# A change to a kernel

A Trainium2 kernel in Tile. Each change is traced through the code before it is run; then its result is given, and at the end why.

## The reference

~~~python
import jax, jax.numpy as jnp
from jax import lax
import numpy as np
D_MODEL = 1024
BATCH = 1
SEQ = 1024
DEPTH = 1
D_MIX = D_MODEL
D_A = D_MIX // 2
D_B = D_MIX - D_A
N_HEADS_A = 4
HEAD_DIM_A = D_A // N_HEADS_A
CHUNK = 128
N_GROUPS_B = 4
GROUP_DIM_B = D_B // N_GROUPS_B
D_IN = 3 * D_A + 2 * D_B
EPS = 1e-6
kernel_name = "hybrid_gmlp_fnet_encoder_layer"
def rms_norm(x, g):
    xf = x.astype(jnp.float32)
    ms = jnp.mean(xf * xf, axis=-1, keepdims=True)
    return (xf * lax.rsqrt(ms + EPS)).astype(x.dtype) * g
def layer_norm(x, g, b):
    xf = x.astype(jnp.float32)
    mu = jnp.mean(xf, axis=-1, keepdims=True)
    var = jnp.mean(jnp.square(xf - mu), axis=-1, keepdims=True)
    return ((xf - mu) * lax.rsqrt(var + EPS)).astype(x.dtype) * g + b
def spatial_gating(u, v, w_s, b_s, ln_g, ln_b):
    bsz, s, _ = u.shape
    v = layer_norm(v, ln_g, ln_b)
    vc = v.reshape(bsz, s // CHUNK, CHUNK, N_HEADS_A, HEAD_DIM_A)
    mixed = jnp.einsum('hpq,bcqhd->bcphd', w_s, vc) + b_s.T[None, None, :, :, None]
    return u * mixed.reshape(bsz, s, D_A)
def fourier_mix(z, w_f, b_f):
    bsz, s, _ = z.shape
    zg = z.reshape(bsz, s, N_GROUPS_B, GROUP_DIM_B).astype(jnp.float32)
    f = jnp.fft.fftn(zg, axes=(1, 3), norm="ortho").real.astype(z.dtype)
    y = jnp.einsum('bsgc,gce->bsge', f, w_f) + b_f
    return y.reshape(bsz, s, D_B)
def setup_inputs(seed: int = 0) -> dict:
    key = jax.random.key(seed)
    ks = jax.random.split(key, 16)
    f32 = jnp.float32
    x = jax.random.normal(ks[0], (BATCH, SEQ, D_MODEL), f32)
    pre_g = 1.0 + 0.02 * jax.random.normal(ks[1], (DEPTH, D_MODEL), f32)
    post_g = 1.0 + 0.02 * jax.random.normal(ks[2], (DEPTH, D_MODEL), f32)
    w_in = jax.random.normal(ks[3], (DEPTH, D_MODEL, D_IN), f32) * D_MODEL ** -0.5
    ln_g = 1.0 + 0.02 * jax.random.normal(ks[4], (DEPTH, D_A), f32)
    ln_b = 0.02 * jax.random.normal(ks[5], (DEPTH, D_A), f32)
    w_s = jax.random.normal(ks[6], (DEPTH, N_HEADS_A, CHUNK, CHUNK), f32) * CHUNK ** -0.5
    b_s = 0.02 * jax.random.normal(ks[7], (DEPTH, N_HEADS_A, CHUNK), f32)
    w_f = jax.random.normal(ks[8], (DEPTH, N_GROUPS_B, GROUP_DIM_B, GROUP_DIM_B), f32) * GROUP_DIM_B ** -0.5
    b_f = 0.02 * jax.random.normal(ks[9], (DEPTH, N_GROUPS_B, GROUP_DIM_B), f32)
    w_out = jax.random.normal(ks[10], (DEPTH, D_MIX, D_MODEL), f32) * D_MIX ** -0.5
    return {"x": x, "pre_g": pre_g, "post_g": post_g, "w_in": w_in,
            "ln_g": ln_g, "ln_b": ln_b, "w_s": w_s, "b_s": b_s,
            "w_f": w_f, "b_f": b_f, "w_out": w_out}
def reference(x, pre_g, post_g, w_in, ln_g, ln_b, w_s, b_s, w_f, b_f, w_out):
    for l in range(DEPTH):
        h = rms_norm(x, pre_g[l])
        p = jnp.einsum('bsd,de->bse', h, w_in[l])
        u_a, v_a, g_a, z_b, g_b = jnp.split(
            p, [D_A, 2 * D_A, 3 * D_A, 3 * D_A + D_B], axis=-1)
        a = spatial_gating(jax.nn.gelu(u_a, approximate=False),
                           jax.nn.gelu(v_a, approximate=False),
                           w_s[l], b_s[l], ln_g[l], ln_b[l]) * jax.nn.silu(g_a)
        b = fourier_mix(z_b, w_f[l], b_f[l]) * jax.nn.silu(g_b)
        y = jnp.einsum('bse,ed->bsd', jnp.concatenate([a, b], axis=-1), w_out[l])
        x = x + rms_norm(y, post_g[l])
    return x
_first_inputs = setup_inputs
def setup_inputs(seed=0):
    import zlib
    import numpy as np
    out = dict(_first_inputs(seed))
    spreads = {}
    factors = {}
    for name, (base, spread) in spreads.items():
        noise = np.random.default_rng([zlib.crc32(name.encode()), seed]).standard_normal(out[name].shape)
        drawn = base * np.exp(spread * noise) if base else spread * noise
        out[name] = __import__('jax').numpy.asarray(drawn.astype(out[name].dtype))
    for name, factor in factors.items():
        out[name] = (out[name] * factor).astype(out[name].dtype)
    return out
_narrow_inputs = setup_inputs
def setup_inputs(seed=0):
    out = dict(_narrow_inputs(seed))
    wider = {'post_g': 4.42, 'ln_g': 7.21, 'ln_b': 6.11, 'b_s': 6.78, 'b_f': 4.28}
    for name, times in wider.items():
        mean = out[name].mean()
        out[name] = (mean + times * (out[name] - mean)).astype(out[name].dtype)
    return out
_drawn_inputs = setup_inputs
def setup_inputs(seed=0):
    import zlib
    import numpy as np
    out = dict(_drawn_inputs(seed))
    spreads = {}
    factors = {}
    for name, (base, spread) in spreads.items():
        noise = np.random.default_rng([zlib.crc32(name.encode()), seed]).standard_normal(out[name].shape)
        drawn = base * np.exp(spread * noise) if base else spread * noise
        out[name] = __import__('jax').numpy.asarray(drawn.astype(out[name].dtype))
    for name, factor in factors.items():
        out[name] = (out[name] * factor).astype(out[name].dtype)
    return out
~~~

## The kernel

This version passes the check below.

~~~python
from contextlib import ExitStack
import concourse.bass as bass
import concourse.tile as tile
from concourse import mybir
from concourse.masks import make_identity
from concourse._compat import with_exitstack
F32 = mybir.dt.float32
F32R = mybir.dt.float32r
AF = mybir.ActivationFunctionType
ALU = mybir.AluOpType
PE = mybir.EngineType.PE
P = 128
S = 1024
D = 1024
KT = D // P
EPS = 1e-6
WARM = 8
RSQRT2 = 0.7071067811865476
@with_exitstack
def encoder_layer_kernel(
    ctx: ExitStack,
    tc: tile.TileContext,
    x0: bass.AP,
    xT: bass.AP,
    x: bass.AP,
    w_nat: bass.AP,
    w_fea: bass.AP,
    w_out: bass.AP,
    w_sT: bass.AP,
    w_f: bass.AP,
    b_s: bass.AP,
    post_g: bass.AP,
    dft: bass.AP,
    out: bass.AP,
):
    nc = tc.nc
    big = ctx.enter_context(tc.tile_pool(name="big", bufs=1))
    con = ctx.enter_context(tc.tile_pool(name="con", bufs=1))
    sm = ctx.enter_context(tc.tile_pool(name="sm", bufs=4))
    ps = ctx.enter_context(tc.tile_pool(name="ps", bufs=8, space=bass.MemoryType.PSUM))
    NS = 36
    def slot(name, shape=(P, 1024), dt=F32):
        return big.tile(list(shape), dt, tag="S", name=name, bufs=NS)
    def tmp(name, shape=(P, 1024), dt=F32):
        return big.tile(list(shape), dt, tag="tmp", name=name, bufs=4)
    def raw_slot(name):
        return big.tile([P, 1024], F32, tag="raw", name=name, bufs=4)
    def bank(name):
        return ps.tile([P, 512], F32, tag="ps", name=name)
    def split(src, hi, lo, hi_on_act=True):
        if hi_on_act:
            nc.scalar.copy(hi, src)
        else:
            nc.vector.tensor_copy(hi, src)
        nc.vector.tensor_tensor(lo, src, hi.bitcast(F32), op=ALU.subtract)
    def mm3(o, lh, ll, rh, rl, start, stop):
        nc.tensor.matmul(o, lh, rh, start=start, stop=False)
        nc.tensor.matmul(o, lh, rl, start=False, stop=False)
        nc.tensor.matmul(o, ll, rh, start=False, stop=stop)
    head = big.tile([P, 20 + S], F32, tag="raw", name="head", bufs=4)
    wv0 = raw_slot("wv0")
    nc.sync.dma_start(head[:, 0:276], x0[:, 0:276])
    nc.sync.dma_start(wv0[:, 0:512], w_nat[1, 0])
    nc.sync.dma_start(head[:, 276:1044], x0[:, 276:1044])
    vec_sb = con.tile([P, 20], F32, name="vec_sb")
    nc.vector.tensor_copy(vec_sb, head[:, 0:20])
    pre_g, ln_g, b_f, ln_b = (vec_sb[:, a:b] for a, b in ((0, 8), (8, 12), (12, 16), (16, 20)))
    ones = con.tile([P, P], F32, name="ones")
    nc.vector.memset(ones, 1.0)
    ones_r = con.tile([P, P], F32R, name="ones_r")
    nc.scalar.copy(ones_r, ones)
    expo = con.tile([P, 8], F32, name="expo")
    nc.gpsimd.memset(expo, -0.5)
    eps = con.tile([P, 1], F32, name="eps")
    nc.gpsimd.memset(eps, EPS)
    ident = con.tile([P, P], F32, name="ident")
    make_identity(nc, ident)
    def rsqrt(dst, src):
        nc.gpsimd.tensor_tensor(dst, src, expo[:, 0:src.shape[1]], op=ALU.pow)
    pe_order = tc.manual_schedule(engines={PE})
    ctx.enter_context(pe_order)
    warm = bank("warm")
    for i in range(WARM):
        nc.tensor.matmul(warm[:, 0:P], ones, ones, start=True, stop=True)
    halves = [slice(0, 512), slice(512, 1024)]
    hh, hl, wv = [], [], []
    sq = tmp("sq")
    xs = {}
    def square(kt):
        if kt == 0:
            nc.scalar.activation(sq, xs[kt], AF.Square)
        else:
            sq1 = tmp(f"sq{kt}")
            nc.scalar.activation(sq1, xs[kt], AF.Square)
            nc.vector.tensor_tensor(sq, sq, sq1, op=ALU.add)
    for kt in range(KT):
        if kt == 0:
            xr, pg = head[:, 20:1044], head[:, 0:1]
        else:
            xr = raw_slot(f"xr{kt}")
            nc.sync.dma_start(xr, xT[kt - 1])
            pg = pre_g[:, kt:kt + 1]
        if kt % 2 == 0:
            wr = wv0 if kt == 0 else raw_slot(f"wv{kt}")
            wv.append((slot(f"wvh{kt}", (P, 2, 512), F32R), slot(f"wvl{kt}", (P, 2, 512), F32R)))
        wrv = wr.rearrange("p (k n) -> p k n", k=2)[:, kt % 2]
        wh, wl = (t[:, kt % 2] for t in wv[-1])
        if kt > 0:
            nc.sync.dma_start(wrv, w_nat[1, kt])
        h = slot(f"hh{kt}", dt=F32R)
        l = slot(f"hl{kt}", dt=F32R)
        hh.append(h)
        hl.append(l)
        if kt == 0:
            split(wrv, wh, wl, hi_on_act=False)
        for sl in ([slice(0, 256), slice(256, 640), slice(640, 1024)] if kt == 0 else [slice(0, 1024)]):
            nc.scalar.activation(h[:, sl], xr[:, sl], AF.Copy, scale=pg)
            nc.vector.scalar_tensor_tensor(l[:, sl], xr[:, sl], pg, h[:, sl].bitcast(F32), op0=ALU.mult, op1=ALU.subtract)
        if kt > 0:
            split(wrv, wh, wl)
        if kt > 0:
            square(kt - 1)
        xs[kt] = xr
    square(KT - 1)
    sqh = tmp("sqh", dt=F32R)
    sql = tmp("sql", dt=F32R)
    split(sq, sqh, sql)
    def tok(t, t1):
        return t[:, t1::8]
    def chunk(t, c):
        return t[:, c * P:(c + 1) * P]
    def row_sum(o, hi, lo, sl):
        nc.tensor.matmul(o, ones_r, hi[:, sl], start=True, stop=False)
        nc.tensor.matmul(o, ones_r, lo[:, sl], start=False, stop=True)
    rcol = con.tile([P, 16], F32, name="rcol")
    msq = con.tile([P, 8], F32, name="msq")
    R = con.tile([P, S], F32, name="R")
    Rq = [sm.tile([P, 512], F32, tag="t", name=f"Rq{i}", bufs=4) for i in range(2)]
    def stat_rows(i):
        prow = bank(f"prow{i}")
        row_sum(prow, sqh, sql, halves[i])
        nc.scalar.copy(Rq[i], prow)
    def diagonal(o, t, scale):
        nc.vector.scalar_tensor_tensor(sm.tile([P, P], F32, name="junk", bufs=2), t, scale, ident, op0=ALU.mult, op1=ALU.mult, accum_out=o)
    def stat_finish():
        for i in range(8):
            diagonal(msq[:, i:i + 1], chunk(Rq[i // 4], i % 4), 1.0 / D)
        nc.vector.tensor_scalar_add(msq, msq, EPS)
        rsqrt(rcol[:, 0:8], msq)
    def rstd_row():
        for i, sl in enumerate(halves):
            r = R[:, sl]
            nc.scalar.activation(r, Rq[i], AF.Sqrt, bias=eps, scale=1.0 / D)
            nc.vector.reciprocal(r, r)
            t = sm.tile([P, 512], F32, tag="t", name=f"newton{i}", bufs=4)
            nc.vector.tensor_tensor(t, r, r, op=ALU.mult)
            nc.vector.scalar_tensor_tensor(t, Rq[i], D * EPS, t, op0=ALU.add, op1=ALU.mult)
            nc.vector.tensor_scalar(t, t, -0.5 / D, 1.5, op0=ALU.mult, op1=ALU.add)
            nc.vector.tensor_tensor(r, r, t, op=ALU.mult)
        for i in range(8):
            diagonal(rcol[:, 8 + i:9 + i], tok(R, i), 1.0)
    v = []
    def v_finish(c, pv):
        if c % 2 == 0:
            v.append(slot(f"v{c}", (P, 2, 512)))
        vt = v[-1][:, c % 2]
        nc.scalar.activation(vt, pv, AF.Gelu, scale=rcol[:, c:c + 1])
        st = sm.tile([P, 6], F32, name="st")
        nc.vector.bn_stats(st, vt)
        mv = sm.tile([P, 2], F32, name="mv")
        nc.vector.bn_aggr(mv, st)
        ve = sm.tile([P, 1], F32, name="ve")
        nc.vector.tensor_scalar_add(ve, mv[:, 1:2], EPS)
        rs = sm.tile([P, 1], F32, name="rs")
        rsqrt(rs, ve)
        nc.vector.tensor_scalar(vt, vt, mv[:, 0:1], rs, op0=ALU.subtract, op1=ALU.mult)
    def v_step(pv, c, kt):
        wh, wl = (t[:, kt % 2] for t in wv[kt // 2])
        mm3(pv, chunk(hh[kt], c), chunk(hl[kt], c), wh, wl, kt == 0, kt == KT - 1)
    def load_pair(src, name):
        wr = raw_slot(f"{name}r")
        nc.sync.dma_start(wr.rearrange("p (k n) -> p k n", k=2), src.rearrange("k p n -> p k n"))
        wh = slot(f"{name}h", (P, 2, 512), F32R)
        wl = slot(f"{name}l", (P, 2, 512), F32R)
        split(wr.rearrange("p (k n) -> p k n", k=2), wh, wl)
        return wh, wl
    ws_sb = con.tile([P, 512], F32, name="ws_sb")
    Tb = con.tile([P, 512], F32, name="Tb")
    cs_sb = con.tile([P, 2, P], F32, name="cs_sb")
    wf_sb = con.tile([P, 512], F32, name="wf_sb")
    def z_gather(t1):
        g = [tmp(f"zg{t1}{i}", (P, 2, 4, P), F32R) for i in range(2)]
        for kt in range(KT):
            o = g[kt // 4][:, :, kt % 4]
            (nc.vector.tensor_copy if t1 not in (2, 3) else nc.scalar.copy)(o[:, 0], tok(hh[kt].bitcast(F32), t1))
            nc.scalar.copy(o[:, 1], tok(hl[kt].bitcast(F32), t1))
        return g
    def const_load():
        nc.sync.dma_start(ws_sb, w_sT)
        nc.sync.dma_start(Tb, b_s.broadcast_to([P, 512]))
        nc.sync.dma_start(cs_sb, dft[:, 1040:1296].rearrange("p (a b) -> p a b", a=2))
        nc.sync.dma_start(wf_sb, w_f)
    pvs = [bank(f"pv{c}") for c in range(7)]
    for cs in (range(2), range(2, 5), range(5, 7)):
        for term in range(3):
            for c in cs:
                nc.tensor.matmul(pvs[c], chunk((hl if term == 2 else hh)[0], c), wv[0][term == 1][:, 0], start=term == 0, stop=False)
    for kt in range(1, KT):
        for c in range(7):
            v_step(pvs[c], c, kt)
            if kt == KT - 1:
                v_finish(c, pvs[c])
            if (kt, c) in ((5, 6), (6, 2)):
                stat_rows(kt - 5)
        if kt == 6:
            stat_finish()
            wz = [load_pair(w_nat[0, 2 * i:2 * i + 2], f"wz{i}") for i in range(4)]
            zg = [z_gather(t1) for t1 in range(2)]
            const_load()
            rstd_row()
    pv = bank("pv7")
    for kt in range(KT):
        v_step(pv, 7, kt)
    v_finish(7, pv)
    def feature_load(f):
        wr = raw_slot(f"wf{f}r")
        nc.sync.dma_start(wr, w_fea[f])
        wh = slot(f"wf{f}h", dt=F32R)
        wl = slot(f"wf{f}l", dt=F32R)
        split(wr, wh, wl)
        return wh, wl
    z = []
    def z_block(t1):
        pz = bank(f"pz{t1}")
        for kt in range(KT):
            wh, wl = (t[:, kt % 2] for t in wz[kt // 2])
            mm3(pz, zg[t1][kt // 4][:, 0, kt % 4], zg[t1][kt // 4][:, 1, kt % 4], wh, wl, kt == 0, kt == KT - 1)
        if t1 < 6:
            zg.append(z_gather(t1 + 2))
        if t1 % 2 == 0:
            z.append(slot(f"z{t1}", (P, 2, 512)))
        nc.scalar.activation(z[-1][:, t1 % 2], pz, AF.Copy, scale=rcol[:, 8 + t1:9 + t1])
    Z = []
    def dft_group(g):
        H = tmp(f"H{g}", (P, 8, 130))
        for j in range(4):
            ph = bank(f"ph{g}{j}")
            for i, t1 in enumerate((j, j + 4)):
                nc.tensor.matmul(ph[:, i * 130:(i + 1) * 130], z[t1 // 2][:, t1 % 2, g * P:(g + 1) * P], dft_sb[:, t1 * 130:(t1 + 1) * 130], start=i == 0, stop=i == 1, skip_group_check=True)
            nc.scalar.copy(H[:, j::4, :], ph[:, 0:260].rearrange("p (i n) -> p i n", i=2))
        T = tmp(f"T{g}", (P, 8, 130))
        nc.vector.tensor_tensor(T[:, 4:8], H[:, 0:4], H[:, 4:8], op=ALU.add)
        nc.vector.tensor_tensor(H[:, 4:8], H[:, 0:4], H[:, 4:8], op=ALU.subtract)
        nc.vector.tensor_tensor(T[:, 0:2], T[:, 4:6], T[:, 6:8], op=ALU.add)
        nc.vector.tensor_tensor(T[:, 2:4], T[:, 4:6], T[:, 6:8], op=ALU.subtract)
        Zg = slot(f"Z{g}", (P, 2, 8, 65))
        def ri(t):
            return t.rearrange("p (r k) -> p r k", r=2)
        def zz(a, b):
            if a <= b:
                flat = Zg.rearrange("p r k n -> p (r k) n")
                return flat[:, a:a + 8 + (b - a) + 1:8 + (b - a), :]
            flat = Zg.rearrange("p r k n -> p (r k) n")
            return flat[:, a:b + 8 + 1:8 + b - a, :]
        def tt(o, a, b, op):
            nc.vector.tensor_tensor(o, a, b, op=op)
        c0, d0, c1, d1 = (ri(T[:, i]) for i in range(4))
        b0, b1, b2, b3 = (ri(H[:, 4 + i]) for i in range(4))
        p_, m_, ep, em = (ri(T[:, 4 + i]) for i in range(4))
        tt(zz(0, 0), c0, d0, ALU.add)
        tt(zz(4, 4), c0, d0, ALU.subtract)
        tt(zz(2, 6), c1, d1[:, ::-1], ALU.add)
        tt(zz(6, 2), c1, d1[:, ::-1], ALU.subtract)
        tt(p_, b1, b3, ALU.add)
        tt(m_, b1, b3, ALU.subtract)
        tt(ep, b0, b2[:, ::-1], ALU.add)
        tt(em, b0, b2[:, ::-1], ALU.subtract)
        np_, nm = c0, c1
        tt(np_, m_, p_[:, ::-1], ALU.add)
        tt(nm, m_, p_[:, ::-1], ALU.subtract)
        def stt(o, n, c, e):
            nc.vector.scalar_tensor_tensor(o, n, c, e, op0=ALU.mult, op1=ALU.add)
        stt(zz(1, 7), np_, RSQRT2, ep)
        stt(zz(5, 3), np_, -RSQRT2, ep)
        stt(zz(7, 1), nm, RSQRT2, em)
        stt(zz(3, 5), nm, -RSQRT2, em)
        Z.append(Zg)
    cw = {}
    def channel_dft():
        cwh = slot("cwh", (P, 2, 512), F32R)
        cwl = slot("cwl", (P, 2, 512), F32R)
        for i in range(2):
            pc = bank(f"pc{i}")
            mm3(pc, csh[:, i], csl[:, i], wfh, wfl, True, True)
            split(pc, cwh[:, i], cwl[:, i])
            cw[i] = (cwh[:, i], cwl[:, i])
    def gate_bias():
        pt = bank("pt")
        row_sum(pt, wss[:, 0], wss[:, 1], slice(0, 512))
        for hd in range(4):
            sl = slice(hd * P, (hd + 1) * P)
            nc.vector.scalar_tensor_tensor(Tb[:, sl], pt[:, sl], ln_b[:, hd:hd + 1], Tb[:, sl], op0=ALU.mult, op1=ALU.add)
    for t1 in range(8):
        z_block(t1)
        if t1 == 1:
            wss = slot("wss", (P, 2, 512), F32R)
            split(ws_sb, wss[:, 0], wss[:, 1])
            wq = [feature_load(0)]
        elif t1 == 3:
            gate_bias()
        elif t1 == 5:
            wq.append(feature_load(1))
    dft_sb = tmp("dft_sb", (P, 1040))
    nc.sync.dma_start(dft_sb, dft[:, 0:1040])
    def feature_tile(f, epilogue, between=None):
        wh, wl = wq[f]
        for half, sl in enumerate(halves):
            pf = bank(f"pf{f}{half}")
            for kt in range(KT):
                ks = slice(kt * P, (kt + 1) * P)
                mm3(pf, wh[:, ks], wl[:, ks], hh[kt][:, sl], hl[kt][:, sl], kt == 0, kt == KT - 1)
            if between and half == 0:
                between()
            epilogue(half, sl, pf)
        if f + 2 < 12:
            wq.append(feature_load(f + 2))
    Bf = []
    def fourier_group(g):
        Bg = slot(f"B{g}", (P, 8, P))
        Bf.append(Bg)
        gs = slice(g * P, (g + 1) * P)
        zs = Z[g]
        for half in range(2):
            pp = bank(f"pp{g}{half}")
            pq = bank(f"pq{g}{half}")
            for o, r in ((pp, 0), (pq, 1)):
                zh, zl = (t[:, r, half * 4:half * 4 + 4, :] for t in zs)
                mm3(o[:, 0:260], cw[r][0][:, gs], cw[r][1][:, gs], zh, zl, True, True)
            pb = sm.tile([P, 4, 65], F32, name="pb", bufs=2)
            nc.scalar.activation(pb.rearrange("p k n -> p (k n)"), pp[:, 0:260], AF.Identity, bias=b_f[:, g:g + 1])
            qv = pq[:, 0:260].rearrange("p (k n) -> p k n", k=4)
            nc.vector.tensor_tensor(Bg[:, half * 4:half * 4 + 4, 0:65], pb, qv, op=ALU.add)
            lo = 4 - half * 4
            rev = Bg[:, lo:lo + 4, 127:64:-1][:, ::-1, :]
            nc.vector.tensor_tensor(rev, pb[:, :, 1:64], qv[:, :, 1:64], op=ALU.subtract)
    A = {}
    def gate_head(hd):
        A[hd] = slot(f"A{hd}")
        hs = slice(hd * P, (hd + 1) * P)
        tb = Tb[:, hs].unsqueeze(1).broadcast_to([P, 4, P])
        for half, sl in enumerate(halves):
            pg = bank(f"pg{hd}{half}")
            for i in range(4):
                c = half * 4 + i
                nc.tensor.matmul(pg[:, i * P:(i + 1) * P], v[c // 2][:, c % 2, hs], ws_sb[:, hs], start=i == 0, stop=i == 3, skip_group_check=True)
            nc.vector.scalar_tensor_tensor(A[hd][:, sl].rearrange("p (c n) -> p c n", c=4), pg.rearrange("p (c n) -> p c n", c=4), ln_g[:, hd:hd + 1], tb, op0=ALU.mult, op1=ALU.add)
    mh, ml = [], []
    def scaled(pf, sl, func):
        t = sm.tile([P, 512], F32, tag="t", name="t", bufs=4)
        nc.vector.tensor_tensor(t, pf, R[:, sl], op=ALU.mult)
        nc.scalar.activation(t, t, func)
        return t
    def u_epilogue(f):
        def run(half, sl, pf):
            t = scaled(pf, sl, AF.Gelu)
            nc.vector.tensor_tensor(A[f][:, sl], A[f][:, sl], t, op=ALU.mult)
        return run
    def g_epilogue(f, src):
        m0 = slot(f"mh{f}", dt=F32R)
        m1 = slot(f"ml{f}", dt=F32R)
        mh.append(m0)
        ml.append(m1)
        def run(half, sl, pf):
            t = scaled(pf, sl, AF.Silu)
            nc.vector.tensor_tensor(t, t, src[:, sl], op=ALU.mult)
            split(t, m0[:, sl], m1[:, sl])
        return run
    for f in range(4):
        feature_tile(f, u_epilogue(f), lambda: gate_head(f))
        dft_group(f)
        if f == 1:
            wfs = slot("wfs", (P, 2, 512), F32R)
            css = slot("css", (P, 2, 2, P), F32R)
            wfh, wfl, csh, csl = wfs[:, 0], wfs[:, 1], css[:, 0], css[:, 1]
            split(wf_sb, wfh, wfl)
            split(cs_sb, csh, csl)
    channel_dft()
    for f in range(4, 8):
        zs = tmp(f"Zh{f - 4}", (P, 2, 8, 65), F32R), tmp(f"Zl{f - 4}", (P, 2, 8, 65), F32R)
        split(Z[f - 4], *zs)
        Z[f - 4] = zs
        feature_tile(f, g_epilogue(f - 4, A[f - 4]))
        fourier_group(f - 4)
    woh, wol = [[], []], [[], []]
    def out_load(half, i):
        wr = raw_slot(f"wo{half}{i}")
        wrv = wr.rearrange("p (k n) -> p k n", k=2)
        nc.sync.dma_start(wrv, w_out[2 * i:2 * i + 2, :, half * 512:(half + 1) * 512].rearrange("k p n -> p k n"))
        wh = slot(f"wo{half}{i}h", (P, 2, 512), F32R)
        wl = slot(f"wo{half}{i}l", (P, 2, 512), F32R)
        split(wrv, wh, wl)
        woh[half].append(wh)
        wol[half].append(wl)
    for f in range(8, 12):
        feature_tile(f, g_epilogue(f - 4, Bf[f - 8].rearrange("p k n -> p (k n)")))
        out_load(0, f - 8)
    for i in range(4):
        out_load(1, i)
    pg_sb = tmp("pg_sb")
    nc.sync.dma_start(pg_sb, post_g.broadcast_to([P, D]))
    nc.vector.tensor_scalar_mul(pg_sb, pg_sb, float(D) ** 0.5)
    x_t = x.rearrange("(c p) d -> c p d", c=8)
    out_t = out.rearrange("(c p) d -> c p d", c=8)
    xin, yt, ssq = {}, {}, {}
    def x_load(i):
        xin[i] = raw_slot(f"x{i}")
        nc.sync.dma_start(xin[i], x_t[i])
    def y_part(i, j, lo, hi):
        w = hi - lo
        half, a = lo // 512, lo % 512
        py = bank(f"py{i}{j}")[:, 0:w]
        ss = slice(i * P, (i + 1) * P)
        for e in range(8):
            mm3(py, mh[e][:, ss], ml[e][:, ss], woh[half][e // 2][:, e % 2, a:a + w], wol[half][e // 2][:, e % 2, a:a + w], e == 0, e == 7)
        if j == 0:
            ssq[i] = sm.tile([P, 4], F32, name="ssq")
            yt[i] = tmp(f"y{i}")
        jk = sm.tile([P, 512], F32, name="jk", bufs=2)
        nc.scalar.activation(jk[:, 0:w], py, AF.Square, accum_out=ssq[i][:, j:j + 1])
        return py
    def y_scale(i, py, lo, hi):
        nc.vector.tensor_tensor(yt[i][:, lo:hi], py, pg_sb[:, lo:hi], op=ALU.mult)
    def y_tile(i, parts, outs):
        n = len(parts)
        part = sm.tile([P, 1], F32, name="part")
        rs = sm.tile([P, 1], F32, name="rsy")
        for j, (lo, hi) in enumerate(parts):
            py = y_part(i, j, lo, hi)
            if j < n - 1:
                y_scale(i, py, lo, hi)
                prev = D * EPS if j == 0 else part
                nc.vector.tensor_scalar_add(part, ssq[i][:, j:j + 1], prev)
            yield
        nc.vector.tensor_tensor(part, ssq[i][:, n - 1:n], part, op=ALU.add)
        rsqrt(rs, part)
        y_scale(i, py, lo, hi)
        for lo, hi in outs:
            nc.vector.scalar_tensor_tensor(yt[i][:, lo:hi], yt[i][:, lo:hi], rs, xin[i][:, lo:hi], op0=ALU.mult, op1=ALU.add)
            nc.sync.dma_start(out_t[i][:, lo:hi], yt[i][:, lo:hi])
        yield
    parts = [(0, 512), (512, 1024)]
    for i in range(3):
        x_load(i)
    first = [y_tile(i, parts, [(0, D)]) for i in range(2)]
    for _ in range(3):
        for g in first:
            next(g)
    for i in range(2, 8):
        if i > 2:
            x_load(i)
        last = i == 7
        for _ in y_tile(i, [(0, 512), (512, 768), (768, 1024)] if last else parts, parts if last else [(0, D)]):
            pass
def _dft_consts():
    import numpy as np
    t2, t1, k2 = np.arange(128)[:, None, None], np.arange(8)[None, :, None], np.arange(65)[None, None, :]
    a = 2 * np.pi * ((k2 * (8 * t2 + t1)) % 1024) / 1024
    m = np.stack([np.cos(a), -np.sin(a)], axis=2).reshape(128, 1040)
    c = np.arange(128)
    b = 2 * np.pi * ((c[:, None] * c[None, :]) % 128) / 128
    n = 1.0 / np.sqrt(1024.0 * 128.0)
    return np.concatenate([m, n * np.cos(b), n * np.sin(b)], axis=1).astype(np.float32)
def kernel(**inputs):
    import numpy as np
    import concourse.bacc as _bacc
    from concourse.bass_utils import run_bass_kernel_spmd as _run
    a = {k: np.asarray(v) for k, v in inputs.items()}
    x = a["x"][0]
    w = a["w_in"][0]
    u, v, ga, z, gb = (w[:, i * 512:(i + 1) * 512] for i in range(5))
    fea = np.concatenate([u, ga, gb], axis=1).reshape(8, 128, 12, 128).transpose(2, 1, 0, 3).reshape(12, 128, 1024)
    arrays = {
        "x0": np.concatenate([a["pre_g"].reshape(8, 128).T, a["ln_g"].reshape(4, 128).T, a["b_f"].reshape(4, 128).T, a["ln_b"].reshape(4, 128).T, x.T[0:128]], axis=1),
        "xT": x.T[128:].reshape(7, 128, 1024),
        "x": x,
        "w_nat": np.stack([z.reshape(8, 128, 512), v.reshape(8, 128, 512)]),
        "w_fea": fea,
        "w_out": a["w_out"][0].reshape(8, 128, 1024),
        "w_sT": a["w_s"][0].transpose(2, 0, 1).reshape(128, 512),
        "w_f": a["w_f"][0].transpose(1, 0, 2).reshape(128, 512),
        "b_s": a["b_s"].reshape(1, 512),
        "post_g": a["post_g"].reshape(1, 1024),
        "dft": _dft_consts(),
    }
    arrays = {f"in_{k}": np.ascontiguousarray(v) for k, v in arrays.items()}
    nc = _bacc.Bacc("TRN2", target_bir_lowering=False, num_devices=1)
    args = {k[3:]: nc.dram_tensor(k, v.shape, mybir.dt.from_np(v.dtype), kind="ExternalInput").ap() for k, v in arrays.items()}
    args["out"] = nc.dram_tensor("out_0", (S, D), F32, kind="ExternalOutput").ap()
    with tile.TileContext(nc) as tc:
        encoder_layer_kernel(tc, **args)
    r = _run(nc, [arrays], core_ids=[0])
    return r.results[0]["out_0"].reshape(1, S, D)
~~~

## The check

Each version is built for the chip and then run in the instruction-level simulator with its race detector on. The run must end, and the outputs must be finite and agree with the reference within bounds. A version can fail by a data race, a semaphore race, a deadlock, NaN or inf, wrong values, a read of memory that it has not written, or a refusal by the build. The simulator fills memory that was never written with NaN and refuses most reads of bytes that still belong to an earlier tile. Tile gives a tile its slot at its first write; tiles of one tag take their slots in the order in which the code first writes them, while other ready work may be reordered; a deadlock over slots is found when the kernel is built.

## Change 1, to the kernel above

~~~diff
--- before.py
+++ after.py
@@ -38,11 +38,11 @@
     con = ctx.enter_context(tc.tile_pool(name="con", bufs=1))
     sm = ctx.enter_context(tc.tile_pool(name="sm", bufs=4))
     ps = ctx.enter_context(tc.tile_pool(name="ps", bufs=8, space=bass.MemoryType.PSUM))
-    NS = 36
+    NS = 35
     def slot(name, shape=(P, 1024), dt=F32):
         return big.tile(list(shape), dt, tag="S", name=name, bufs=NS)
     def tmp(name, shape=(P, 1024), dt=F32):
-        return big.tile(list(shape), dt, tag="tmp", name=name, bufs=4)
+        return big.tile(list(shape), dt, tag="tmp", name=name, bufs=6)
     def raw_slot(name):
         return big.tile([P, 1024], F32, tag="raw", name=name, bufs=4)
     def bank(name):
@@ -125,14 +125,12 @@
     sqh = tmp("sqh", dt=F32R)
     sql = tmp("sql", dt=F32R)
     split(sq, sqh, sql)
-    def tok(t, t1):
-        return t[:, t1::8]
     def chunk(t, c):
         return t[:, c * P:(c + 1) * P]
     def row_sum(o, hi, lo, sl):
         nc.tensor.matmul(o, ones_r, hi[:, sl], start=True, stop=False)
         nc.tensor.matmul(o, ones_r, lo[:, sl], start=False, stop=True)
-    rcol = con.tile([P, 16], F32, name="rcol")
+    rcol = con.tile([P, 8], F32, name="rcol")
     msq = con.tile([P, 8], F32, name="msq")
     R = con.tile([P, S], F32, name="R")
     Rq = [sm.tile([P, 512], F32, tag="t", name=f"Rq{i}", bufs=4) for i in range(2)]
@@ -146,7 +144,7 @@
         for i in range(8):
             diagonal(msq[:, i:i + 1], chunk(Rq[i // 4], i % 4), 1.0 / D)
         nc.vector.tensor_scalar_add(msq, msq, EPS)
-        rsqrt(rcol[:, 0:8], msq)
+        rsqrt(rcol, msq)
     def rstd_row():
         for i, sl in enumerate(halves):
             r = R[:, sl]
@@ -157,8 +155,6 @@
             nc.vector.scalar_tensor_tensor(t, Rq[i], D * EPS, t, op0=ALU.add, op1=ALU.mult)
             nc.vector.tensor_scalar(t, t, -0.5 / D, 1.5, op0=ALU.mult, op1=ALU.add)
             nc.vector.tensor_tensor(r, r, t, op=ALU.mult)
-        for i in range(8):
-            diagonal(rcol[:, 8 + i:9 + i], tok(R, i), 1.0)
     v = []
     def v_finish(c, pv):
         if c % 2 == 0:
@@ -177,28 +173,40 @@
     def v_step(pv, c, kt):
         wh, wl = (t[:, kt % 2] for t in wv[kt // 2])
         mm3(pv, chunk(hh[kt], c), chunk(hl[kt], c), wh, wl, kt == 0, kt == KT - 1)
-    def load_pair(src, name):
-        wr = raw_slot(f"{name}r")
-        nc.sync.dma_start(wr.rearrange("p (k n) -> p k n", k=2), src.rearrange("k p n -> p k n"))
-        wh = slot(f"{name}h", (P, 2, 512), F32R)
-        wl = slot(f"{name}l", (P, 2, 512), F32R)
-        split(wr.rearrange("p (k n) -> p k n", k=2), wh, wl)
-        return wh, wl
+    wz = []
+    acc = con.tile([P, 260], F32, name="acc")
+    h512 = con.tile([P, KT], F32, name="h512")
+    def wz_load(i):
+        wr = raw_slot(f"wz{i}")
+        wrv = wr.rearrange("p (k n) -> p k n", k=2)
+        nc.sync.dma_start(wrv, w_nat[0, 2 * i:2 * i + 2].rearrange("k p n -> p k n"))
+        fw = tmp(f"fw{i}", (P, 2, 512))
+        w4 = wrv.rearrange("p k (g c) -> p k g c", g=4)
+        e4 = fw[:, :, 0:260].rearrange("p k (g c) -> p k g c", g=4)
+        o4 = fw[:, :, 260:512].rearrange("p k (g c) -> p k g c", g=4)
+        a, b = w4[:, :, :, 1:64], w4[:, :, :, 127:64:-1]
+        nc.vector.tensor_tensor(e4[:, :, :, 1:64], a, b, op=ALU.add)
+        nc.vector.tensor_tensor(o4, a, b, op=ALU.subtract)
+        nc.vector.tensor_copy(e4[:, :, :, 0:65:64], w4[:, :, :, 0:65:64])
+        for k in range(2):
+            kt = 2 * i + k
+            h5 = h512[:, kt:kt + 1]
+            nc.vector.tensor_tensor(h5, hh[kt].bitcast(F32)[:, 512:513], hl[kt].bitcast(F32)[:, 512:513], op=ALU.add)
+            if kt == 0:
+                nc.vector.tensor_scalar_mul(acc, fw[:, k, 0:260], h5)
+            else:
+                nc.vector.scalar_tensor_tensor(acc, fw[:, k, 0:260], h5, acc, op0=ALU.mult, op1=ALU.add)
+        t = slot(f"wzh{i}", (P, 2, 512), F32R), slot(f"wzl{i}", (P, 2, 512), F32R)
+        split(fw, *t)
+        wz.append(t)
     ws_sb = con.tile([P, 512], F32, name="ws_sb")
     Tb = con.tile([P, 512], F32, name="Tb")
-    cs_sb = con.tile([P, 2, P], F32, name="cs_sb")
+    cs_sb = con.tile([P, 129], F32, name="cs_sb")
     wf_sb = con.tile([P, 512], F32, name="wf_sb")
-    def z_gather(t1):
-        g = [tmp(f"zg{t1}{i}", (P, 2, 4, P), F32R) for i in range(2)]
-        for kt in range(KT):
-            o = g[kt // 4][:, :, kt % 4]
-            (nc.vector.tensor_copy if t1 not in (2, 3) else nc.scalar.copy)(o[:, 0], tok(hh[kt].bitcast(F32), t1))
-            nc.scalar.copy(o[:, 1], tok(hl[kt].bitcast(F32), t1))
-        return g
     def const_load():
         nc.sync.dma_start(ws_sb, w_sT)
         nc.sync.dma_start(Tb, b_s.broadcast_to([P, 512]))
-        nc.sync.dma_start(cs_sb, dft[:, 1040:1296].rearrange("p (a b) -> p a b", a=2))
+        nc.sync.dma_start(cs_sb, dft[:, 780:909])
         nc.sync.dma_start(wf_sb, w_f)
     pvs = [bank(f"pv{c}") for c in range(7)]
     for cs in (range(2), range(2, 5), range(5, 7)):
@@ -214,10 +222,10 @@
                 stat_rows(kt - 5)
         if kt == 6:
             stat_finish()
-            wz = [load_pair(w_nat[0, 2 * i:2 * i + 2], f"wz{i}") for i in range(4)]
-            zg = [z_gather(t1) for t1 in range(2)]
+            rstd_row()
+            for i in range(4):
+                wz_load(i)
             const_load()
-            rstd_row()
     pv = bank("pv7")
     for kt in range(KT):
         v_step(pv, 7, kt)
@@ -229,89 +237,105 @@
         wl = slot(f"wf{f}l", dt=F32R)
         split(wr, wh, wl)
         return wh, wl
+    pz = []
+    folds = {}
+    def z_fold(kt):
+        hs = tmp(f"hs{kt}")
+        nc.vector.tensor_tensor(hs, hh[kt].bitcast(F32), hl[kt].bitcast(F32), op=ALU.add)
+        nc.vector.tensor_tensor(hs, hs, R, op=ALU.mult)
+        sd = tmp(f"sd{kt}", (P, 2, 4, P))
+        hv = hs.rearrange("p (b a) -> p a b", a=8)
+        for i, op in enumerate((ALU.add, ALU.subtract)):
+            nc.vector.tensor_tensor(sd[:, i, 1:4], hv[:, 1:4], hv[:, 7:4:-1, ::-1], op=op)
+            nc.vector.tensor_tensor(sd[:, i, 0, 1:P], hs[:, 4:512:4], hs[:, 1020:512:-4], op=op)
+            nc.vector.tensor_copy(sd[:, i, 0, 0:1], hs[:, 0:1])
+        folds[kt] = tmp(f"fh{kt}", (P, 2, 4, P), F32R), tmp(f"fl{kt}", (P, 2, 4, P), F32R)
+        split(sd, *folds[kt])
+    def z_step(kt):
+        if kt == 0:
+            pz.extend(bank(f"pz{t}") for t in range(4))
+        fh, fl = folds[kt]
+        wh, wl = (t[:, kt % 2] for t in wz[kt // 2])
+        for t in range(4):
+            for i, cs in enumerate((slice(0, 260), slice(260, 512))):
+                for j, (l, r) in enumerate(((fh, wh), (fh, wl), (fl, wh))):
+                    nc.tensor.matmul(pz[t][:, cs], l[:, i, t], r[:, cs], start=kt == 0 and i == 0 and j == 0, stop=kt == KT - 1 and i == 1 and j == 2, skip_group_check=True)
     z = []
-    def z_block(t1):
-        pz = bank(f"pz{t1}")
-        for kt in range(KT):
-            wh, wl = (t[:, kt % 2] for t in wz[kt // 2])
-            mm3(pz, zg[t1][kt // 4][:, 0, kt % 4], zg[t1][kt // 4][:, 1, kt % 4], wh, wl, kt == 0, kt == KT - 1)
-        if t1 < 6:
-            zg.append(z_gather(t1 + 2))
-        if t1 % 2 == 0:
-            z.append(slot(f"z{t1}", (P, 2, 512)))
-        nc.scalar.activation(z[-1][:, t1 % 2], pz, AF.Copy, scale=rcol[:, 8 + t1:9 + t1])
+    def z_evac():
+        nc.vector.tensor_scalar_mul(acc, acc, R[:, 512:513])
+        for t in range(4):
+            if t % 2 == 0:
+                z.append(slot(f"z{t}", (P, 2, 4, P)))
+            zt = z[-1][:, t % 2]
+            nc.scalar.copy(zt[:, :, 0:65], pz[t][:, 0:260].rearrange("p (g c) -> p g c", g=4))
+            nc.scalar.copy(zt[:, :, 65:P], pz[t][:, 260:512].rearrange("p (g c) -> p g c", g=4))
     Z = []
     def dft_group(g):
-        H = tmp(f"H{g}", (P, 8, 130))
-        for j in range(4):
-            ph = bank(f"ph{g}{j}")
-            for i, t1 in enumerate((j, j + 4)):
-                nc.tensor.matmul(ph[:, i * 130:(i + 1) * 130], z[t1 // 2][:, t1 % 2, g * P:(g + 1) * P], dft_sb[:, t1 * 130:(t1 + 1) * 130], start=i == 0, stop=i == 1, skip_group_check=True)
-            nc.scalar.copy(H[:, j::4, :], ph[:, 0:260].rearrange("p (i n) -> p i n", i=2))
-        T = tmp(f"T{g}", (P, 8, 130))
-        nc.vector.tensor_tensor(T[:, 4:8], H[:, 0:4], H[:, 4:8], op=ALU.add)
-        nc.vector.tensor_tensor(H[:, 4:8], H[:, 0:4], H[:, 4:8], op=ALU.subtract)
-        nc.vector.tensor_tensor(T[:, 0:2], T[:, 4:6], T[:, 6:8], op=ALU.add)
-        nc.vector.tensor_tensor(T[:, 2:4], T[:, 4:6], T[:, 6:8], op=ALU.subtract)
-        Zg = slot(f"Z{g}", (P, 2, 8, 65))
-        def ri(t):
-            return t.rearrange("p (r k) -> p r k", r=2)
-        def zz(a, b):
-            if a <= b:
-                flat = Zg.rearrange("p r k n -> p (r k) n")
-                return flat[:, a:a + 8 + (b - a) + 1:8 + (b - a), :]
-            flat = Zg.rearrange("p r k n -> p (r k) n")
-            return flat[:, a:b + 8 + 1:8 + b - a, :]
+        H = tmp(f"H{g}", (P, 10, 65))
+        T = tmp(f"T{g}", (P, 10, 65))
+        Zm = tmp(f"Zm{g}", (P, 8, 65))
+        pa, pb = bank(f"pa{g}"), bank(f"pb{g}")
+        def mm(o, lhsT, c0, c1, first, last):
+            nc.tensor.matmul(o, lhsT, dft_sb[:, c0:c1], start=first, stop=last, skip_group_check=True)
+        mm(pa[:, 0:260], z[0][:, 0, g], 0, 260, True, False)
+        mm(pa[0:65, 0:260].rearrange("p (m r k) -> p m r k", m=2, r=2)[:, :, 0], acc[:, g * 65:g * 65 + 65], 650, 780, False, False)
+        mm(pa[:, 260:390], z[1][:, 0, g], 390, 520, False, True)
+        mm(pb[:, 0:130], z[0][:, 1, g], 260, 390, True, False)
+        mm(pb[:, 130:260], z[1][:, 1, g], 520, 650, False, True)
+        nc.scalar.copy(H[:, 0:6], pa[:, 0:390].rearrange("p (a k) -> p a k", a=6))
+        nc.scalar.copy(H[:, 6:10], pb[:, 0:260].rearrange("p (a k) -> p a k", a=4))
         def tt(o, a, b, op):
             nc.vector.tensor_tensor(o, a, b, op=op)
-        c0, d0, c1, d1 = (ri(T[:, i]) for i in range(4))
-        b0, b1, b2, b3 = (ri(H[:, 4 + i]) for i in range(4))
-        p_, m_, ep, em = (ri(T[:, 4 + i]) for i in range(4))
-        tt(zz(0, 0), c0, d0, ALU.add)
-        tt(zz(4, 4), c0, d0, ALU.subtract)
-        tt(zz(2, 6), c1, d1[:, ::-1], ALU.add)
-        tt(zz(6, 2), c1, d1[:, ::-1], ALU.subtract)
-        tt(p_, b1, b3, ALU.add)
-        tt(m_, b1, b3, ALU.subtract)
-        tt(ep, b0, b2[:, ::-1], ALU.add)
-        tt(em, b0, b2[:, ::-1], ALU.subtract)
-        np_, nm = c0, c1
-        tt(np_, m_, p_[:, ::-1], ALU.add)
-        tt(nm, m_, p_[:, ::-1], ALU.subtract)
         def stt(o, n, c, e):
             nc.vector.scalar_tensor_tensor(o, n, c, e, op0=ALU.mult, op1=ALU.add)
-        stt(zz(1, 7), np_, RSQRT2, ep)
-        stt(zz(5, 3), np_, -RSQRT2, ep)
-        stt(zz(7, 1), nm, RSQRT2, em)
-        stt(zz(3, 5), nm, -RSQRT2, em)
-        Z.append(Zg)
+        tt(T[:, 0:2], H[:, 6:8], H[:, 8:10], ALU.add)
+        tt(T[:, 2:4], H[:, 6:8], H[:, 8:10], ALU.subtract)
+        h, t, q = H[64:P], T[64:P], Zm[64:P]
+        tt(t[:, 4:6], h[:, 1:4:2], h[:, 5:3:-1], ALU.add)
+        tt(t[:, 6:8], h[:, 1:4:2], h[:, 5:3:-1], ALU.subtract)
+        tt(t[:, 8], t[:, 3], t[:, 0], ALU.add)
+        tt(t[:, 9], t[:, 3], t[:, 0], ALU.subtract)
+        tt(q[:, 0:7:6], t[:, 4:8:2], t[:, 1:3], ALU.add)
+        tt(q[:, 4:1:-2], t[:, 4:8:2], t[:, 1:3], ALU.subtract)
+        stt(q[:, 7:0:-6], t[:, 8:10], RSQRT2, t[:, 5:8:2])
+        stt(q[:, 3:6:2], t[:, 8:10], -RSQRT2, t[:, 5:8:2])
+        h, t, q = H[0:65], T[0:65], Zm[0:65]
+        tt(t[:, 4:6], h[:, 0:3:2], h[:, 4:6], ALU.add)
+        tt(t[:, 6:8], h[:, 0:3:2], h[:, 4:6], ALU.subtract)
+        tt(t[:, 8], t[:, 1], t[:, 2], ALU.add)
+        tt(t[:, 9], t[:, 1], t[:, 2], ALU.subtract)
+        tt(q[:, 0:3:2], t[:, 4:8:2], t[:, 0:4:3], ALU.add)
+        tt(q[:, 4:7:2], t[:, 4:8:2], t[:, 0:4:3], ALU.subtract)
+        stt(q[:, 1:4:2], t[:, 8:10], RSQRT2, t[:, 5:8:2])
+        stt(q[:, 5:8:2], t[:, 8:10], -RSQRT2, t[:, 5:8:2])
+        zs = slot(f"Z{g}", (P, 2, 8, 65), F32R)
+        split(Zm, zs[:, 0], zs[:, 1])
+        Z.append(zs)
     cw = {}
+    def channel_split():
+        wfs = slot("wfs", (P, 2, 512), F32R)
+        css = slot("css", (P, 2, P), F32R)
+        split(wf_sb, wfs[:, 0], wfs[:, 1])
+        split(cs_sb[:, 0:P], css[:, 0], css[:, 1])
+        cw["w"], cw["c"] = wfs, css
     def channel_dft():
-        cwh = slot("cwh", (P, 2, 512), F32R)
-        cwl = slot("cwl", (P, 2, 512), F32R)
-        for i in range(2):
-            pc = bank(f"pc{i}")
-            mm3(pc, csh[:, i], csl[:, i], wfh, wfl, True, True)
-            split(pc, cwh[:, i], cwl[:, i])
-            cw[i] = (cwh[:, i], cwl[:, i])
+        ch = slot("cwh", (P, 2, 512), F32R)
+        cl = slot("cwl", (P, 2, 512), F32R)
+        pc = bank("pc")
+        mm3(pc, cw["c"][:, 0], cw["c"][:, 1], cw["w"][:, 0], cw["w"][:, 1], True, True)
+        split(pc, ch[:, 0], cl[:, 0])
+        for t in (ch, cl):
+            nc.vector.tensor_scalar_mul(t[:, 1], t[:, 0].bitcast(F32), cs_sb[:, 128:129])
+        cw["m"] = ch, cl
     def gate_bias():
         pt = bank("pt")
         row_sum(pt, wss[:, 0], wss[:, 1], slice(0, 512))
         for hd in range(4):
             sl = slice(hd * P, (hd + 1) * P)
             nc.vector.scalar_tensor_tensor(Tb[:, sl], pt[:, sl], ln_b[:, hd:hd + 1], Tb[:, sl], op0=ALU.mult, op1=ALU.add)
-    for t1 in range(8):
-        z_block(t1)
-        if t1 == 1:
-            wss = slot("wss", (P, 2, 512), F32R)
-            split(ws_sb, wss[:, 0], wss[:, 1])
-            wq = [feature_load(0)]
-        elif t1 == 3:
-            gate_bias()
-        elif t1 == 5:
-            wq.append(feature_load(1))
-    dft_sb = tmp("dft_sb", (P, 1040))
-    nc.sync.dma_start(dft_sb, dft[:, 0:1040])
+    wss = slot("wss", (P, 2, 512), F32R)
+    split(ws_sb, wss[:, 0], wss[:, 1])
+    wq = [feature_load(f) for f in range(2)]
     def feature_tile(f, epilogue, between=None):
         wh, wl = wq[f]
         for half, sl in enumerate(halves):
@@ -322,27 +346,25 @@
             if between and half == 0:
                 between()
             epilogue(half, sl, pf)
+            after(2 * f + half)
         if f + 2 < 12:
             wq.append(feature_load(f + 2))
     Bf = []
     def fourier_group(g):
-        Bg = slot(f"B{g}", (P, 8, P))
+        Bg = tmp(f"B{g}", (P, 8, P))
         Bf.append(Bg)
         gs = slice(g * P, (g + 1) * P)
-        zs = Z[g]
+        ch, cl = cw["m"]
         for half in range(2):
-            pp = bank(f"pp{g}{half}")
-            pq = bank(f"pq{g}{half}")
-            for o, r in ((pp, 0), (pq, 1)):
-                zh, zl = (t[:, r, half * 4:half * 4 + 4, :] for t in zs)
-                mm3(o[:, 0:260], cw[r][0][:, gs], cw[r][1][:, gs], zh, zl, True, True)
-            pb = sm.tile([P, 4, 65], F32, name="pb", bufs=2)
-            nc.scalar.activation(pb.rearrange("p k n -> p (k n)"), pp[:, 0:260], AF.Identity, bias=b_f[:, g:g + 1])
-            qv = pq[:, 0:260].rearrange("p (k n) -> p k n", k=4)
-            nc.vector.tensor_tensor(Bg[:, half * 4:half * 4 + 4, 0:65], pb, qv, op=ALU.add)
+            ks = slice(half * 4, half * 4 + 4)
+            po = [bank(f"po{g}{half}{i}") for i in range(2)]
+            for i in range(2):
+                mm3(po[i][:, 0:260], ch[:, i, gs], cl[:, i, gs], Z[g][:, 0, ks], Z[g][:, 1, ks], True, True)
+            p0, p1 = (p[:, 0:260].rearrange("p (k n) -> p k n", k=4) for p in po)
+            nc.scalar.activation(Bg[:, ks, 0:65], p0, AF.Identity, bias=b_f[:, g:g + 1])
             lo = 4 - half * 4
             rev = Bg[:, lo:lo + 4, 127:64:-1][:, ::-1, :]
-            nc.vector.tensor_tensor(rev, pb[:, :, 1:64], qv[:, :, 1:64], op=ALU.subtract)
+            nc.vector.tensor_scalar_add(rev, p1[:, :, 1:64], b_f[:, g:g + 1])
     A = {}
     def gate_head(hd):
         A[hd] = slot(f"A{hd}")
@@ -375,22 +397,31 @@
             nc.vector.tensor_tensor(t, t, src[:, sl], op=ALU.mult)
             split(t, m0[:, sl], m1[:, sl])
         return run
+    z_at = {2: 0, 3: 1, 5: 2, 6: 3, 8: 4, 9: 5, 11: 6, 12: 7}
+    dft_sb = slot("dft_sb", (P, 780))
+    def after(i):
+        if i == 0:
+            gate_bias()
+        if i in z_at:
+            z_step(z_at[i])
+            if z_at[i] < 6:
+                z_fold(z_at[i] + 2)
+        if i == 9:
+            channel_split()
+        if i == 12:
+            channel_dft()
+            z_evac()
+        if 13 <= i <= 16:
+            dft_group(i - 13)
+        if 14 <= i <= 17:
+            fourier_group(i - 14)
+    nc.sync.dma_start(dft_sb, dft[:, 0:780])
+    for kt in range(2):
+        z_fold(kt)
     for f in range(4):
         feature_tile(f, u_epilogue(f), lambda: gate_head(f))
-        dft_group(f)
-        if f == 1:
-            wfs = slot("wfs", (P, 2, 512), F32R)
-            css = slot("css", (P, 2, 2, P), F32R)
-            wfh, wfl, csh, csl = wfs[:, 0], wfs[:, 1], css[:, 0], css[:, 1]
-            split(wf_sb, wfh, wfl)
-            split(cs_sb, csh, csl)
-    channel_dft()
     for f in range(4, 8):
-        zs = tmp(f"Zh{f - 4}", (P, 2, 8, 65), F32R), tmp(f"Zl{f - 4}", (P, 2, 8, 65), F32R)
-        split(Z[f - 4], *zs)
-        Z[f - 4] = zs
         feature_tile(f, g_epilogue(f - 4, A[f - 4]))
-        fourier_group(f - 4)
     woh, wol = [[], []], [[], []]
     def out_load(half, i):
         wr = raw_slot(f"wo{half}{i}")
@@ -425,7 +456,7 @@
         if j == 0:
             ssq[i] = sm.tile([P, 4], F32, name="ssq")
             yt[i] = tmp(f"y{i}")
-        jk = sm.tile([P, 512], F32, name="jk", bufs=2)
+        jk = sm.tile([P, 512], F32, tag="t", name="jk", bufs=4)
         nc.scalar.activation(jk[:, 0:w], py, AF.Square, accum_out=ssq[i][:, j:j + 1])
         return py
     def y_scale(i, py, lo, hi):
@@ -463,13 +494,19 @@
             pass
 def _dft_consts():
     import numpy as np
-    t2, t1, k2 = np.arange(128)[:, None, None], np.arange(8)[None, :, None], np.arange(65)[None, None, :]
-    a = 2 * np.pi * ((k2 * (8 * t2 + t1)) % 1024) / 1024
-    m = np.stack([np.cos(a), -np.sin(a)], axis=2).reshape(128, 1040)
-    c = np.arange(128)
-    b = 2 * np.pi * ((c[:, None] * c[None, :]) % 128) / 128
+    r, k2, c = np.arange(128), np.arange(65), np.arange(128)
+    def cis(s):
+        a = 2 * np.pi * ((s[:, None] * k2[None, :]) % 1024) / 1024
+        return np.stack([np.cos(a), -np.sin(a)], axis=1)
+    u = cis(4 * r)
+    sign = np.where(r % 2 == 0, 1.0, -1.0)[:, None, None]
+    m = [u, sign * u, cis(1 + 8 * r), cis(2 + 8 * r), cis(3 + 8 * r)]
+    alt = np.broadcast_to(np.where(k2 % 2 == 0, 1.0, -1.0), (128, 2, 65))
+    b = 2 * np.pi * ((c[:, None] * np.where(r <= 64, r, r - 64)[None, :]) % 128) / 128
     n = 1.0 / np.sqrt(1024.0 * 128.0)
-    return np.concatenate([m, n * np.cos(b), n * np.sin(b)], axis=1).astype(np.float32)
+    cs = n * np.where(r <= 64, np.cos(b), np.sin(b))
+    parts = [t.reshape(128, 130) for t in m + [alt]] + [cs, np.where(r <= 64, 1.0, -1.0)[:, None]]
+    return np.concatenate(parts, axis=1).astype(np.float32)
 def kernel(**inputs):
     import numpy as np
     import concourse.bacc as _bacc
~~~

### Trace

1. The diff, hunk by hunk.
 - `NS` goes 36 to 35, and tag `tmp` goes 4 to 6 buffers.
 - `tok`, the upper half of `rcol` and its diagonals go; `rsqrt` writes all of `rcol`.
 - `load_pair` and `z_gather` become `wz_load`, which folds weight columns into `fw` and accumulates token 512 in `acc`. `cs_sb` becomes [P,129]. `rstd_row()` moves ahead of the loads.
 - `z_block` becomes `z_fold`, `z_step` and `z_evac`, with four `pz` banks. `dft_group`, `channel_dft` and `fourier_group` are rewritten.
 - The `for t1 in range(8)` loop goes, and with it the place where `gate_bias()` was called. `feature_tile` gains `after(2 * f + half)`.
 - `pb` goes, `jk` joins tag `t`, and `B` moves to `tmp`. The host table becomes 909 columns.

2. Space, padded to 32 bytes.
 - Before: S 36×4160, tmp 4×4160 and raw 4×4192 give 183168; con is 13056 and sm 16320, so 212544.
 - After: S 35×4160, tmp 6×4096 and raw 16768 give 186944; con is 13632 and sm 10112, so 210688.
 - The Trainium skill gives about 208 KiB usable (212992) on its SBUF page. The new total fits.

3. Does S deadlock at 35?
 - At kt=7: 16 `hh`/`hl`, 8 `wv`, 8 `wz` and `v0`, `v2`, `v4` make 35, and `v6` is the 36th.
 - The pv7 matmuls need neither `v6` nor its bank. Finishing kt 0 and 1 of pv7 releases `wv[0]`, so `v6` gets a slot.
 - At i=14: 16 + wf7/wf8 4 + mh/ml 8 + cw 2 + z 2 + `dft_sb` 1 + `A3` 1 + `Z0` 1 = 35, and `Z1` is the 36th. The `fourier_group(0)` matmuls read `Z0` and cw only, so they run and free `Z0`.
 - At i=16, `ml4` is the 36th. The `dft_group(3)` matmuls do not need it and release `z` and `dft_sb`.
 - At `out_load(0, 1)` the last tile is the 36th. Features 10 and 11 run on weights already loaded and free wf and then `hh`/`hl`. No cycle.

4. tmp slots and PSUM banks.
 - `fh0`, `fl0`, `hs1`, `sd1`, `fh1`, `fl1` are six, and `hs1` ends after `sd1`. At i=16, `B0`, `B1`, `H3`, `T3`, `Zm3`, `B2` are six. Both fit.
 - Four `pz` banks live from i=2 to i=12, leaving four for `pf`, `pg` and `pc`. `pt` is used at i=0, before them. This closes.

5. Is the PSUM accumulation in `z_step` right? Only kt=0, i=0, j=0 has `start`. It clears the bank's bits. Columns 260:512 are first written with bits clear and overwrite, then add. In `dft_group`, the first matmul of `pa` starts the bank; the `acc` matmul adds onto columns 0:65 and 130:195 of rows 0..64; columns 260:390 overwrite. The Trainium skill's PSUM page describes exactly this behaviour.

6. Does the token fold cover 1024 tokens? `hs[:, 4:512:4]` and `hs[:, 1020:512:-4]` are 127 each. Token 0 is copied. Residues 1..3 pair with `hv[:, 7:4:-1, ::-1]`, token 8b+a with 1024−(8b+a). Token 512 comes through `acc`, scaled by `R[:, 512:513]`, and the alternating row at 650:780 gives (−1)^k2 for both even and odd q. Complete.

7. Is the butterfly right? For even rows: q=0 is t4+T0, q=2 is t6+T3, q=1 is t5+√½(T1+T2), q=3 is t7+√½(T1−T2). These match c·cos + s·sin over residues 1, 2, 3. For odd rows: q=6 is t6+T2, q=1 is t7+√½(T3−T0), q=7 is t5+√½(T3+T0). These match s·cos − c·sin. Row 64 is written first by the 64:128 half and then overwritten by the 0:65 half; its T[0:4] inputs survive. Correct.

8. Column fold and channel weights. `a` and `b` have 63 columns (1..63 and 127..65); `0:65:64` picks 0 and 64. 4×65 + 4×63 = 512. `cs` has cos for r≤64 and sin of r−64 beyond; column 128 of `cs_sb` (dft column 908) flips the odd rows, giving mirrored tokens. `rev` maps q to 7−q and n to 128−n. Correct.

9. Are `Bf` reads ready? `Bf[0]` is appended at i=14, `Bf[3]` at i=17. `g_epilogue(7, Bf[3]...)` is called for f=11, after i=17. `jk` in tag `t` shares four [P,512] buffers with tiles of the same size. Closed.

10. New operands. The outputs and inputs starting at partition 64 have 64 partitions; those starting at 0 have 65. PSUM reads are by ScalarE or VectorE. `po` has one PSUM input per instruction. `e4` and `o4` have three free dims. Nothing illegal shows.

11. The removed loop held `elif t1 == 3: gate_bias()`. Who now writes `Tb` before its readers? `const_load` loads `b_s` into `Tb`. `gate_bias` adds the other bias term: `Tb[:, sl] = pt * ln_b + Tb`, where `pt` is the row sum of `w_s`. Its call is now in `after(0)`.

12. Order inside the first feature tile. For f=0, half=0, `feature_tile` runs the matmuls, then `if between and half == 0: between()`, then `epilogue(half, sl, pf)`, then `after(2 * f + half)`. The `between` is `lambda: gate_head(f)`, so `gate_head(0)` is traced before `gate_bias()`.

13. Is the read in `gate_head(0)` deferred? It builds `tb = Tb[:, hs]` for columns 0:128 and, for both token halves, issues `scalar_tensor_tensor(A[hd]..., ln_g..., tb, op0=ALU.mult, op1=ALU.add)` at once. The later `gate_bias` write to `Tb[:, 0:128]` is ordered after that read as a write-after-read. Dependencies follow code order, so no schedule puts the update first. There is no race; head 0 deterministically gets `b_s` alone.

14. Does anything else supply the missing term? `v_finish` only normalizes: `(vt - mean) * rs`. `ln_g` is the scalar in `gate_head`. `ln_b` appears only in `gate_bias`. Heads 1, 2, 3 are traced at i=2, 4, 6, after `after(0)`, and are right. Head 0 loses `ln_b[c] * Σ_q w_s[0,p,q]` on all 1024 tokens.

15. Size. `ln_b` has spread 0.02×6.11, about 0.12, and a row sum of 128 entries of spread 128^-0.5 is about 1. The missing term is about 0.12 beside a mixed value of order 1, on 128 of the 1024 columns feeding `w_out`. That is a shift of a percent or more in y, far above fp32 rounding; post-normalization does not remove it.

16. Weighing. Slots, banks, space and the rewritten Fourier algebra close. The certain fault on every schedule is the `Tb` read of `gate_head(0)` before `gate_bias`. All values stay finite and all bytes are written (`Tb` holds `b_s`), so the forecast is finite wrong values; the remaining doubt is how loose the bounds are.

Verdict before the run: it gives wrong values (chance of passing: 5 in 100).

### Result

The version gave wrong values.

~~~text
output 0 (1, 1024, 1024): relative error 3.504e-02 (under 2e-2 is asked for); farthest at (0, 49, 163): -2.0877604484558105 for -0.9421646595001221
~~~

## Trying a fix

Steps 11 to 14 already find this fault: `gate_head(0)` reads `Tb` before `after(0)` calls `gate_bias()`, so head 0 lacks its `ln_b` term. That deterministic loss fits output 0's relative error of 3.504e-02 against 2e-2; position (0, 49, 163) belongs to no skipped write.

~~~diff
--- before.py
+++ after.py
@@ -368,4 +368,6 @@
     A = {}
     def gate_head(hd):
+        if hd == 0:
+            gate_bias()
         A[hd] = slot(f"A{hd}")
         hs = slice(hd * P, (hd + 1) * P)
@@ -401,6 +403,4 @@
     dft_sb = slot("dft_sb", (P, 780))
     def after(i):
-        if i == 0:
-            gate_bias()
         if i in z_at:
             z_step(z_at[i])
~~~

All four head columns of `Tb` are now updated before any gate reads them, and the update still happens once. The row-sum matmuls move ahead of `pg00`, still behind the first `pf`; `pt` is taken before the four `pz` banks, and no SBUF tile is added. `wss` ends earlier. The Fourier signs and folds recount correctly, so a second numerical fault is unlikely; a slot cycle or a hidden race is the small remaining risk. Chance of passing: 93 in 100.

The patched version passed the check.

The pass bears out the cause and shows that slots and banks still close; the patched version was not run on a chip. The patch cures the fault, and the order that it adds on `Tb` is the one that the data need. It keeps the rest of the change, giving up only the late place of `gate_bias()`. Calling it once before `for f in range(4)` would also order the update first; no run tested that.

## Why change 1 failed

The deciding rule is code order: where one tile is read and then updated in place, Tile keeps the earlier-written read ahead of the later write. Before the change, `elif t1 == 3: gate_bias()` ran in a loop that ended before any `gate_head`, and that protected `Tb`. A chip would compute the same wrong head, since the fault is in the ordered dataflow (not run).

The trace in hindsight. The forecast before the run was right, by the real cause. Steps 11 to 13 decided it and hold, and step 14 closed the last escape, since `ln_b` enters the arithmetic nowhere else. Step 15's "a percent or more" is borne out by the reported error.

The result settles step 16's doubt about the bounds. The patched version keeps the Fourier algebra of steps 5 to 8 unchanged and passes, so no second fault there pushed the error over the bound.

To carry over. When a change moves a call that updates a tile in place into a callback, write out the order of the callbacks in the first trip and check that the update is written before the first reader that needs the updated values. Tile orders a read that the code writes first before the later write, so such a slip gives no race, and it gives finite wrong values where the tile already holds finite data, as `Tb` held `b_s` here.
